# A change to a kernel

A Trainium2 kernel in raw Bass. Each change is traced through the code before it is run; then its result is given, and at the end why.

## The inputs

From the reference program:

~~~python
D_MODEL = 1024
BATCH = 1
SEQ = 512
DEPTH = 1
MEM_LEN = 256
ATT_HEADS = 16
ATT_KV_HEADS = 4
ATT_HEAD_DIM = 64
WINDOW = 128
HG_HEADS = 8
HG_DK = 128
HG_DV = D_MODEL // HG_HEADS
HG_CHUNK = 64
X_HEADS = 4
X_HEAD_DIM = D_MODEL // X_HEADS
N_GROUPS = 4
EXPERTS_PER_GROUP = 8
N_EXPERTS = N_GROUPS * EXPERTS_PER_GROUP
TOP_K = 2
EXPERT_FF = 512
EPS = 1e-6
NEG_BIG = -1e30
F_FLOOR = 1e-30
ATT_Q = ATT_HEADS * ATT_HEAD_DIM
ATT_KV = ATT_KV_HEADS * ATT_HEAD_DIM
HG_K = HG_HEADS * HG_DK
HG_V = HG_HEADS * HG_DV
IN_WIDTHS = (ATT_Q, ATT_KV, ATT_KV, HG_K, HG_K, HG_V, HG_V, D_MODEL, D_MODEL)
P_IN = ATT_Q + 2 * ATT_KV + 2 * HG_K + 2 * HG_V + 2 * D_MODEL
kernel_name = "hybrid_swa_sink_hgrn2_gated_merge_hier_moe"
_drawn_inputs = setup_inputs
def setup_inputs(seed: int = 0) -> dict:
    key = jax.random.key(seed)
    ks = jax.random.split(key, 20)
    n = jax.random.normal
    D = D_MODEL
    return {
        "x": n(ks[0], (BATCH, SEQ, D), jnp.float32),
        "mem": n(ks[1], (BATCH, MEM_LEN, D), jnp.float32),
        "mix_norm": 1.0 + 0.05 * n(ks[2], (DEPTH, D), jnp.float32),
        "w_in": n(ks[3], (DEPTH, D, P_IN), jnp.float32) * D ** -0.5,
        "b_in": 0.02 * n(ks[4], (DEPTH, P_IN), jnp.float32),
        "attn_sinks": 0.5 * n(ks[5], (DEPTH, ATT_HEADS), jnp.float32),
        "hg_lb_logits": 0.5 * n(ks[6], (DEPTH, HG_K), jnp.float32),
        "hg_out_norm": 1.0 + 0.05 * n(ks[7], (DEPTH, HG_DV), jnp.float32),
        "w_out": n(ks[8], (DEPTH, D, D), jnp.float32) * D ** -0.5,
        "cross_norm": 1.0 + 0.05 * n(ks[9], (DEPTH, D), jnp.float32),
        "mem_norm": 1.0 + 0.05 * n(ks[10], (D,), jnp.float32),
        "w_cq": n(ks[11], (DEPTH, D, D), jnp.float32) * D ** -0.5,
        "w_ckv": n(ks[12], (DEPTH, D, 2 * D), jnp.float32) * D ** -0.5,
        "w_co": n(ks[13], (DEPTH, D, D), jnp.float32) * D ** -0.5,
        "ffn_norm": 1.0 + 0.05 * n(ks[14], (DEPTH, D), jnp.float32),
        "w_router": n(ks[15], (DEPTH, D, N_GROUPS + N_EXPERTS), jnp.float32) * D ** -0.5,
        "b_router": 0.01 * n(ks[16], (DEPTH, N_GROUPS + N_EXPERTS), jnp.float32),
        "w_gate_up": n(ks[17], (DEPTH, N_EXPERTS, D, 2 * EXPERT_FF), jnp.float32) * D ** -0.5,
        "w_down": n(ks[18], (DEPTH, N_EXPERTS, EXPERT_FF, D), jnp.float32) * EXPERT_FF ** -0.5,
        "final_norm": 1.0 + 0.05 * n(ks[19], (D,), jnp.float32),
    }
def setup_inputs(seed=0):
    import zlib
    import numpy as np
    out = dict(_drawn_inputs(seed))
    spreads = {}
    factors = {'attn_sinks': 8.0,
     'cross_norm': 3.005,
     'mem_norm': 2.872,
     'ffn_norm': 2.717,
     'b_router': 6.891}
    for name, (base, spread) in spreads.items():
        noise = np.random.default_rng([zlib.crc32(name.encode()), seed]).standard_normal(out[name].shape)
        drawn = base * np.exp(spread * noise) if base else spread * noise
        out[name] = __import__('jax').numpy.asarray(drawn.astype(out[name].dtype))
    for name, factor in factors.items():
        out[name] = (out[name] * factor).astype(out[name].dtype)
    return out
~~~

## The kernel

This version passes the check below. Parts that the changes do not touch are left out, as marked.

~~~python
import numpy as np
import concourse.bass as bass
from concourse import mybir
from concourse.alu_op_type import AluOpType as ALU
from contextlib import ExitStack
F32 = mybir.dt.float32
BF16 = mybir.dt.bfloat16
I32 = mybir.dt.int32
U32 = mybir.dt.uint32
ACT = mybir.ActivationFunctionType
AX = mybir.AxisListType
P = 128
SEQ, D, MEM = 512, 1024, 256
NT, MT, KC = SEQ // P, MEM // P, D // P
HEADS, KVH, HD = 16, 4, 64
NJ = 8
XH, XD = 4, 256
NG, EPG, NE, FF = 4, 8, 32, 512
# ... lines 19 to 22 left out
LN_EXP_SET = "natural_log_exp_and_others"
SLOTS = 64
# ... lines 25 to 30 stand in the diff
PAIR_AT = (0, 7, 15)
ITEMS = 22
VALUE_AT = 14
HALF_K, HALF_T = KC // 2, SEQ // 2
class Steps:
    def __init__(self, eng, sem, turn=0, per=0):
        self.eng, self.sem, self.base, self.per, self.n = eng, sem, turn * per, per, 0
# ... lines 38 to 40 left out
    def sync(self):
        self.eng.wait_ge(self.sem, self.base + self.n)
    def link(self, ins):
        self.did(ins)
        self.sync()
# ... lines 46 to 56 left out
def build_kernel(nc, x, mem, mix_norm, w_in, b_in, attn_sinks, hg_lb_logits, hg_out_norm, w_out, cross_norm,
                 mem_norm, w_cq, w_ckv, w_co, ffn_norm, w_router, b_router, w_gate_up, w_down, final_norm, out):
    with ExitStack() as whole:
        def sb(name, shape, dt=F32, ctx=whole):
            return ctx.enter_context(nc.sbuf_tensor(name, shape, dt))
        psum = [whole.enter_context(nc.psum_tensor(f"bank{i}", [P, 512], F32)) for i in range(8)]
        ident = sb("ident", [P, P])
        ones = sb("ones", [P, P])
# ... lines 65 to 67 left out
        slot_row = sb("slot_row", [P, SLOTS])
        pass_first = sb("pass_first", [P, NT, SEQ // SLOTS - 1])
# ... lines 70 to 72 left out
            cols[:, a:b] for a, b in ((0, 60), (60, 68), (68, 76), (76, 84), (84, 92), (92, 100), (100, 101)))
        x_rows = sb("x_rows", [P, NT, D])
# ... lines 75 to 81 stand in the diff
        kv_rows = sb("kv_rows", [P, NT, D])
        k_mem, v_mem = memory_views(kv_rows)
        h_rows = kv_rows
        ring_flat = sb("ring", [P, 4, D])
        ring = ring_flat[:].rearrange("p b (k f) -> p b k f", f=P)
        weights_landed = {n: [whole.enter_context(nc.semaphore(f"{n}_landed{i}")) for i in range(WB)]
                          for n in ("gate_up_lo", "gate_up_hi", "down")}
        ring_landed = [whole.enter_context(nc.semaphore(f"ring_landed{q}")) for q in range(4)]
        mem_home, k_home = (nc.dram_tensor(n, (P, KC, MEM), F32, kind="Internal").ap() for n in ("mem_home", "k_home"))
        x_home = nc.dram_tensor("x_home", (P, NT, D), F32, kind="Internal").ap()
        x_away = whole.enter_context(nc.semaphore("x_away"))
        x_kept = nc.dram_tensor("x_kept", (P, KC, SEQ), F32, kind="Internal").ap()
        front_scope = ExitStack()
        pack = sb("pack", [P, NJ, 12], ctx=front_scope)
        swa_mask = sb("swa_mask", [P, 2 * P], ctx=front_scope)
        level_mask = sb("level_mask", [P, LEVELS, 64], ctx=front_scope)
        h_mix = sb("h_mix", [P, KC, SEQ], ctx=front_scope)
# ... lines 99 to 101 left out
        slot_at = [flat_0[n // 4][:, n % 4 * D:(n % 4 + 1) * D].rearrange("p (k f) -> p k f", f=P) for n in range(NB)]
        i_bias = flat_0[1][:, 3 * D:4 * D]
        k_dup = flat_0[2][:, 0:KVH * SEQ].rearrange("p (h t) -> p h t", t=SEQ)
        v_kv = flat_0[2][:, KVH * SEQ:KVH * SEQ + NT * KVH * HD].rearrange("p (n f) -> p n f", n=NT)
        chunk_keep, state_keys = (flat_0[2][:, n:n + SEQ] for n in (3 * D, 3 * D + SEQ))
# ... lines 107 to 110 left out
        weights_1 = [sb(f"weights_1{n}", [P, 4, D]) for n in ("lo", "hi", "down")]
        weights_2 = [sb("weights_2lo", [P, 4, D]), ring_flat, sb("weights_2down", [P, 4, D])]
# ... lines 113 to 126 left out
def setup_phase(nc, psum, v):
    g = v
    with ExitStack() as ctx:
        def sb(name, shape, dt=F32):
            return ctx.enter_context(nc.sbuf_tensor(name, shape, dt))
        def sem(name):
            return ctx.enter_context(nc.semaphore(name))
        x_t = sb("x_first", [P, KC, SEQ])
        k_mem, h_mix, ring = g["k_mem"], g["h_mix"], g["ring"]
        mem_t = sb("mem_t", [P, KC, MEM])
        x_rows = g["x_rows"]
        mem_rows = sb("mem_rows", [P, MT, D])
        squares = sb("squares", [P, D])
        diag = sb("diag", [P, NT, P])
        rstd = sb("rstd", [P, SEQ])
# ... lines 142 to 155 left out
        ident, ones = g["ident"], g["ones"]
        mem_cols, x_cols = slice(0, MT), slice(MT, MT + NT)
        block = ctx.enter_context(nc.Block())
        def row(a, b, t):
            return small_rows[a:b, :], t.rearrange("(k p) -> k p", p=P)
        row_loads = [row(60, 68, g["mix_norm"][0]), row(68, 76, g["mem_norm"]), row(0, 60, g["b_in"][0]),
                     row(76, 84, g["cross_norm"][0]), row(84, 92, g["ffn_norm"][0]),
                     row(92, 100, g["hg_lb_logits"][0]), row(100, 101, g["hg_out_norm"][0])]
# ... lines 164 to 193 left out
        def _(act):
# ... lines 195 to 200 left out
            def root(rows, n, cols, before):
                for t in range(n):
# ... lines 203 to 205 left out
                    act.activation(squares[:], rows[:, t], ACT.Square, scale=D ** -0.5,
# ... lines 207 to 221 left out
        def _(pool):
            st = Steps(pool, const)
            for t, c in ((ident, 0.0), (ones, 1.0), (g["mean_d"], 1.0 / D), (g["eps"], EPS), (g["tri"], 1.0),
# ... lines 225 to 227 left out
            st.did(pool.affine_select(out=ident[:], in_=ident[:], compare_op=ALU.not_equal, fill=1.0, base=0,
                                      pattern=[[-1, P]], channel_multiplier=1))
            st.did(pool.affine_select(out=g["tri"][:], in_=g["tri"][:], compare_op=ALU.is_gt, fill=0.0, base=0,
                                      pattern=[[1, P]], channel_multiplier=-1))
            m = g["swa_mask"]
            st.did(pool.affine_select(out=m[:], in_=m[:], compare_op=ALU.is_ge, fill=NEG, base=P,
# ... lines 234 to 240 left out
            st.did(pool.iota(g["slot_row"][:], [[1, SLOTS]], base=0, channel_multiplier=0,
                             allow_small_or_imprecise_dtypes=True))
            st.did(pool.iota(g["pass_first"][:], [[0, NT], [SLOTS, SEQ // SLOTS - 1]], base=SLOTS,
                             channel_multiplier=0, allow_small_or_imprecise_dtypes=True))
# ... lines 245 to 263 left out
        def _(pe):
# ... lines 265 to 276 left out
            def spread_rstd(tiles, value):
                pe.wait_ge(spread, value)
                for t in range(tiles):
                    mm = pe.matmul(psum[6][:, t * P:(t + 1) * P], ones[:], diag[:, t], start=True, stop=True)
# ... lines 281 to 303 left out
            for n in range(KC, BLOCKS):
                weights_in(n)
                for t in range(1 if n < KC + 2 else NT):
                    for k in range(KC):
# ... lines 308 to 310 left out
                        if n < KC + 2:
                            mm = pe.matmul(psum[n % 4][:], ring[:, n % 4, k], h_mix[:, k], **ends)
                        else:
                            mm = pe.matmul(psum[n % 4][:, t * P:(t + 1) * P], h_mix[:, k, t * P:(t + 1) * P],
# ... lines 315 to 317 left out
        def _(dve):
# ... lines 319 to 357 left out
            for k in range(KC):
                dve.wait_ge(x_got, k + 1)
                dve.scalar_tensor_tensor(h_mix[:, k], x_t[:, k], g_mix[:, k:k + 1], rstd[:], ALU.mult,
# ... lines 361 to 363 left out
            for q in range(2):
                n = KC + q
                dve.wait_ge(mm_done, n + 1)
                for u in range(2):
                    src = slice(u * HD, (u + 1) * HD)
                    for half in range(2):
                        last = dve.tensor_scalar(g["k_dup"][half * HD:(half + 1) * HD, 2 * q + u], psum[n % 4][src, :],
# ... lines 371 to 378 left out
def mixer_phase(nc, psum, g):
    ident, eps = g["ident"], g["eps"]
    with ExitStack() as ctx:
        def sb(name, shape, dt=F32, c=ctx):
            return c.enter_context(nc.sbuf_tensor(name, shape, dt))
        mix = g["mix"]
        with ExitStack() as inner:
            def t2(name, shape=(P, SEQ)):
                return [sb(f"{name}{i}", list(shape), c=inner) for i in range(2)]
            def sem(name):
                return inner.enter_context(nc.semaphore(name))
# ... lines 390 to 395 left out
            e0, e1, f1, f2 = (v_mem_flat[:, SEQ * i:SEQ * (i + 1)] for i in range(4))
            e = [e0, e1]
            s = sb("s", [P, SEQ], c=inner)
            dd = [sb(f"dd{i}", [P, SEQ], c=inner) for i in range(4)]
            e_b = sb("e_b", [P, SEQ], c=inner)
            rr = [sb(f"rr{i}", [P, SEQ], c=inner) for i in range(4)]
            ke, qe = sb("ke", [P, SEQ], c=inner), sb("qe", [P, SEQ], c=inner)
# ... lines 403 to 413 left out
            mean_v = g["mean_v"]
            h_mix = g["h_mix"]
            landed = g["win_landed"]
            items, taken, sums, joined = sem("items_done"), sem("items_taken"), sem("weight_sums"), sem("quarters_joined")
            v_ready, qkb = sem("v_ready"), sem("q_k_decay_ready")
            mem_back, k_back = sem("mem_back"), sem("k_mem_back")
            e_used = sem("e_used")
            cur, k_cur, v_cur, exps, lns, gates, prj, late = (
                sem("now_ready"), sem("k_now"), sem("v_now"), sem("gate_exp"), sem("f_ln"), sem("f_ready"),
                sem("proj_steps"), sem("att_gate_steps"))
            proj_done = sem("proj_done")
# ... lines 425 to 438 left out
            tiles = [(u, n, half) for u in range(2) for n in range(NT) for half in range(2) if n or half]
# ... lines 440 to 445 left out
            w_sums = [[flat[:, (3 * i + n) * SEQ:(3 * i + n + 1) * SEQ].rearrange("p (k f) -> p k f", f=P) for n in range(3)]
                      for i in range(2)]
            parts = [flat[:, 6 * SEQ + n * HALF_T:6 * SEQ + (n + 1) * HALF_T] for n in range(3)]
            gh = tmp[:].rearrange("p l c t -> p (l c t)")
            quarter = token_quarters(h_mix)
            t_1, t_2, t_3, t_4 = (g["h_sums"][:, i] for i in range(4))
            def both(par, pos):
# ... lines 453 to 463 left out
            def _(sp):
                win = g["w_in"][0].rearrange("(k p) f -> p k f", p=P)
                FREED = {0: 7, 1: None, 4: 14, 6: None, 2: 15, 5: 22, 3: None}
                def freed(turn, q):
                    if FREED[q]:
                        sp.wait_ge(items, ITEMS * turn + FREED[q])
                with sp.Fori(1, NJ) as j:
                    for q in FREED:
                        src = win[:, :, bass.ds(sp.snap(cols[q] + j * P), P)]
                        freed(j, q)
                        sp.dma_start(ring[q], src).then_inc(landed[q], 16)
# ... lines 475 to 480 left out
                sp.dma_start(mem_t, g["mem_home"]).then_inc(mem_back, 16)
# ... lines 482 to 487 left out
                sp.wait_ge(items, ITEMS * NJ + ITEMS + 1)
                values_in(NB)
                sp.wait_ge(ptr, 4 * NJ)
                sp.dma_start(g["k_mem"], g["k_home"]).then_inc(k_back, 16)
                sp.wait_ge(k_back, 16)
            @block.gpsimd
            def _(pool):
                def sums_of(t, par, pos):
                    a, b = (ring[q] for q in PAIRS_OF[pos])
                    n = 3 * t + pos
                    s_1, s_2, s_4 = w_sums[(par + pos) % 2]
                    low, high = slice(0, HALF_K), slice(HALF_K, KC)
                    if pos:
                        pool.wait_ge(items, ITEMS * t + ITEMS + (7 if pos == 2 else 0))
                    elif not (isinstance(t, int) and t == 0):
# ... lines 503 to 511 left out
                def join(t, par, pos, i):
                    first, second = both(par, pos)
                    half, part, read = ((first[:, 0:HALF_T], parts[0], 2), (second[:, HALF_T:], parts[2], 5),
                                        (second[:, 0:HALF_T], parts[1], 6))[i]
                    pool.wait_ge(taken, ITEMS * t + PAIR_AT[pos] + read)
                    pool.tensor_tensor(half, half, part, ALU.add).then_inc(joined, 1)
                def turn(t, par, m, kv, kvn):
# ... lines 519 to 525 left out
                    if isinstance(t, int) and t == 0:
# ... lines 527 to 538 left out
                    if not (isinstance(t, int) and t == NJ - 1):
                        sums_of(t + 1, 1 - par, 0)
                    pool.wait_ge(taken, ITEMS * t + VALUE_AT + 1)
                    pool.tensor_tensor(vh[par][:], vh[par][:],
                                       g["i_bias"][:, bass.ds(t * P, P)].unsqueeze(1).broadcast_to([P, NT, P]),
# ... lines 544 to 546 left out
                def sub(l, m, mp):
# ... lines 548 to 559 left out
                    nb = SEQ // (2 * h)
# ... lines 561 to 565 left out
            def _(pe):
                pe.sem_inc(items, ITEMS)
                def before(t, i):
                    if not (isinstance(t, int) and ITEMS * t + i < 2):
                        pe.wait_ge(taken, ITEMS * t + i - 1)
                    return psum[i % 2]
                def product(t, par, pos, i):
                    a, b = (ring[q] for q in PAIRS_OF[pos])
                    s_1, s_2, s_4 = w_sums[(par + pos) % 2]
                    high = slice(HALF_K, KC)
# ... lines 576 to 588 left out
                def values(t):
                    pe.wait_ge(landed[2], 16 * t + 16)
                    bank = before(t, VALUE_AT)
                    for tt in range(NT):
                        cs = slice(tt * P, (tt + 1) * P)
                        for k in range(KC):
                            mm = pe.matmul(bank[:, cs], h_mix[:, k, cs], ring[2][:, k], start=(k == 0), stop=(k == KC - 1))
# ... lines 596 to 623 left out
                def memory_values(n):
                    q = n % NB
                    pe.wait_ge(landed[q], 16 * (NJ + 1 + n // NB))
                    if n == 0:
                        pe.wait_ge(mem_back, 16)
# ... lines 629 to 645 left out
                def transposes(first, last):
                    for i in range(first, last):
                        u, n, half = tiles[i]
# ... lines 649 to 652 left out
                def piece(q, m, mp):
                    if q == 0:
# ... lines 655 to 659 left out
                        for u, n in units:
                            bank, c, w = score_at(u, n)
                            rows = slice(u * HD, (u + 1) * HD)
# ... lines 663 to 854 left out
            def _(dve):
# ... lines 856 to 926 left out
                def out_gate(t, par, st):
# ... lines 928 to 933 left out
                    order.ended(st.sem, st.base + st.n)
# ... lines 935 to 972 left out
                def piece(q, m, mp, k):
# ... lines 974 to 990 left out
                    if q == 1:
# ... lines 992 to 994 left out
                        order.ended(k.sem, k.base + k.n)
# ... lines 996 to 1045 left out
def cross_phase(nc, psum, g):
    ident, eps, mix = g["ident"], g["eps"], g["mix"]
    R = g["routing"]
    NR = NG + NE
    with ExitStack() as ctx:
        def sb(name, shape, dt=F32):
            return ctx.enter_context(nc.sbuf_tensor(name, shape, dt))
        def sem(name):
            return ctx.enter_context(nc.semaphore(name))
# ... lines 1055 to 1075 left out
        scores, maxed, exped, normed, turned, rows, outs, taken = (
            sem(n) for n in ("x_scores", "x_max", "x_exp", "x_probs", "x_turned", "x_rows_s", "x_out", "x_taken"))
        x_steps = sem("x_steps")
        logits_mm, rt, r_exp, counts, back, back_got, back_got_v = (
            sem(n) for n in ("logits", "route_steps", "route_exp", "places", "turned_back", "x_rows_taken", "h_rows_taken"))
# ... lines 1081 to 1089 left out
        both = ln[:, 0:NT * NE].rearrange("p (t e) -> p t e", e=NE)
# ... lines 1091 to 1119 left out
        def _(pool):
            pool.iota(rev[:], [[-1, EPG]], base=EPG, channel_multiplier=0,
                      allow_small_or_imprecise_dtypes=True).then_inc(consts, 1)
# ... lines 1123 to 1129 left out
        def _(pe):
# ... lines 1131 to 1155 left out
            def turn_probs(h):
                pe.wait_ge(normed, h + 1)
                for m in range(MT):
                    if h:
                        pe.wait_ge(rows, MT * h - MT + m + 1)
# ... lines 1161 to 1164 left out
            def values(h):
                pe.wait_ge(rows, MT * (h + 1))
# ... lines 1167 to 1175 left out
            def route_rows(n):
                pe.wait_ge(evac, 2 * KC + n + 1)
                if n == 0:
# ... lines 1179 to 1181 left out
                    pe.wait_ge(rows, MT * XH)
# ... lines 1183 to 1230 left out
            def keep_warm(n):
                for _ in range(n):
                    pe.matmul(psum[1][:], ident[:], x_t[:, 0], start=True, stop=True)
            keep_warm(9)
            pe.wait_ge(chosen, 1)
            pe.matmul(psum[0][:, 0:NE], g["tri"][:], both[:, 0], start=True, stop=True)
            pe.matmul(psum[0][:, NE:NT * NE], g["tri"][:], both[:, 1:NT], start=True, stop=False)
# ... lines 1238 to 1244 stand in the diff
            act.dma_start(x_t[:], g["x_kept"]).then_inc(x_back, 16)
            act.dma_start(w_r[:], g["w_router"][0].rearrange("(k p) f -> p k f", p=P)).then_inc(w_r_landed, 16)
# ... lines 1247 to 1255 left out
            for h in range(XH):
# ... lines 1257 to 1263 left out
                def rows_of(h):
                    for m in range(MT):
# ... lines 1266 to 1268 left out
                        act.activation(pt[h % 2][:, m], psum[4 + m][:], ACT.Copy).then_inc(rows, 1)
                rows_of(h)
            for n in range(KC):
# ... lines 1272 to 1275 left out
                for t in range(NT if n < KC - 1 else 2):
                    if n or t:
                        act.wait_ge(sq_rows, NT * n + t)
                    act.activation(squares, here[:, t], ACT.Square, scale=D ** -0.5,
# ... lines 1280 to 1293 left out
        def _(dve):
# ... lines 1295 to 1346 left out
            def rows_scaled(n):
                dve.wait_ge(back_got, n + 1)
                c = slice(n * P, (n + 1) * P)
# ... lines 1350 to 1356 left out
            for t in range(2, NT):
                here = x_rows[:, t, D - P:]
                st.link(dve.tensor_tensor_reduce(squares_v, here, here, 1.0 / D, 0.0, ALU.mult, ALU.add,
# ... lines 1360 to 1399 left out
            dve.tensor_tensor(both, sel1, sel2, ALU.add).then_inc(chosen, 1)
# ... lines 1401 to 1405 left out
            k.did(dve.tensor_tensor(R["weight_1"][:], m1[:], g1[:], ALU.mult))
            k.link(dve.tensor_tensor(t1[:], t1[:], m1[:], ALU.mult))
            k.link(dve.tensor_tensor(R["weight_2"][:], t1[:], g1[:], ALU.mult))
            dve.wait_ge(counts, 1)
            places = psum[0][:, 0:NT * NE].rearrange("p (t e) -> p t e", e=NE)
            pr = prod.rearrange("p t g e -> p t (g e)")
            far = 65536.0
# ... lines 1413 to 1418 stand in the diff
    src = g[source][0].rearrange("e (k p) f -> e p k f", p=P)[bass.ds(e, 1), :, k:k + 4, :]
    eng.dma_start(g["weights"][w][at][:], src.rearrange("o p k f -> (o p) k f")).then_inc(g["weights_landed"][name][w], 16)
# ... lines 1421 to 1423 left out
def load_down(eng, g, e, w):
    load_chunk(eng, g, e, w, "down")
def expert_phase(nc, psum, g):
    ident, h_rows = g["ident"], g["h_rows"]
    R = g["routing"]
    y_dram = nc.dram_tensor("expert_out", (NE * SEQ, D), F32, kind="Internal").ap()
    FC = FF // P
    with ExitStack() as ctx:
        def sb(name, shape, dt=F32, c=ctx):
            return c.enter_context(nc.sbuf_tensor(name, shape, dt))
        def sem(name, c=ctx):
            return c.enter_context(nc.semaphore(name))
        weights = g["weights"]
        sel = [sb(f"select{i}", [P, NT, SLOTS]) for i in range(2)]
        sel_16 = [t[:].bitcast(BF16)[:, :, 0:SLOTS] for t in sel]
        over_x = g["x_rows"][:].bitcast(BF16)
# ... lines 1440 to 1445 stand in the diff
        hh = ee
        h_t = [t[:].rearrange("p (c h s) -> p c h s", c=2, h=2) for t in ee]
        yy = [sb(f"yy{i}", [2 * SLOTS, D // 2]) for i in range(2)]
# ... lines 1449 to 1451 left out
        place, slot_no = (yy[1][:, n * NT * NE:(n + 1) * NT * NE].rearrange("p (t e) -> p t e", e=NE) for n in range(2))
        in_pass = sb("in_pass", [P, NT, SEQ // SLOTS - 1])
        at1, at2 = (sb(n, [P, NT]) for n in ("at1", "at2"))
        def whole_rows(e):
            return isinstance(e, int) and e < EARLY
        def pick(dve, e, q, at):
            return dve.tensor_tensor(sel[q][:] if whole_rows(e) else sel_16[q], g["slot_row"][:].unsqueeze(1).broadcast_to([P, NT, SLOTS]),
                                     at[:, :, bass.ds(e, 1)].broadcast_to([P, NT, SLOTS]), ALU.is_equal)
        def gather(pe, q, bank, whole=False):
            parts = [h_rows] if whole else pieces
            chosen = sel[q] if whole else sel_16[q]
            for t in range(NT):
                for i, part in enumerate(parts):
                    for half in range(2):
                        mm = pe.matmul(bank[half * SLOTS:(half + 1) * SLOTS, :], chosen[:, t],
                                       part[:, t, half * 512:(half + 1) * 512], start=(t == 0 and i == 0),
# ... lines 1468 to 1473 left out
        def gate_up(pe, q, w, bank, ks):
            for k in ks:
                k_half, c = divmod(k, KC // 2)
                halves = weights[w][k_half][:, c].rearrange("p (u h f) -> p h u f", u=2, h=2)
                for half in range(2):
                    out_rows = bank[half * SLOTS:(half + 1) * SLOTS, :].rearrange("p (u f) -> p u f", u=2)
                    mm = pe.matmul(out_rows, xg[q][:, c, k_half], halves[:, half], start=(k == 0), stop=(k == KC - 1))
# ... lines 1481 to 1487 left out
        def down(pe, q, w, bank):
            for f in range(FC):
                half, c = divmod(f, 2)
                for n in range(2):
                    mm = pe.matmul(bank[n * SLOTS:(n + 1) * SLOTS, :], h_t[q][:, c, half], weights[w][2][:, f, n * 512:(n + 1) * 512],
                                   start=(f == 0), stop=(f == FC - 1))
            return mm
        def store_halves(act, row, yy_q, stored):
            for n in range(2):
                act.dma_start(y_dram[row, n * 512:(n + 1) * 512],
                              yy_q[n * SLOTS:(n + 1) * SLOTS, :]).then_inc(stored, 16)
        with ExitStack() as inner:
# ... lines 1500 to 1502 left out
            picked, gathered, xr_got, turned, gath_got, gu_mm, ex, used, hid, dn_mm, y_got = (
                sem(n) for n in ("picked", "rows_gathered", "gathered_taken", "rows_turned", "rows_taken",
                                        "gate_up_mm", "gate_exp", "gate_steps", "hidden", "down_mm", "y_got"))
            hid_turned, hid_got = sem("hidden_turned"), sem("hidden_taken")
            table_steps, e_base_set, maxrow, maxrow_got = (
                sem(n) for n in ("table_steps", "e_base_set", "places_max", "longest_s"))
# ... lines 1509 to 1514 stand in the diff
                if not isinstance(n, int) or n > 0:
                    eng.wait_ge(s, n)
# ... lines 1517 to 1526 left out
            def sync_main(sp):
                def turn(e, q, w, i, j):
                    if not (isinstance(e, int) and e >= NE - WB):
                        sp.wait_ge(gu_mm, e + 1)
                        load_gate_up(sp, g, e + WB, w)
                    if not (isinstance(e, int) and (e < 1 or e - 1 >= NE - WB)):
# ... lines 1533 to 1538 left out
            def tensor_main(pe):
                def gather_of(e, q):
                    pe.wait_ge(picked, e + 1)
                    after(pe, xr_got, e)
                    if isinstance(e, int) and e == EARLY:
# ... lines 1544 to 1551 left out
                def hidden_of(e, q):
                    pe.wait_ge(hid, e + 1)
                    after(pe, hid_got, e - 1)
                    turn_hidden(pe, q, T[q]).then_inc(hid_turned, 1)
                def down_of(e, q, w, j):
                    pe.wait_ge(hid_got, e + 1)
                    pe.wait_ge(dn[w], 16 * j + 16)
                    after(pe, y_got, e - 1)
                    down(pe, q, w, Y[q]).then_inc(dn_mm, 1)
                def turn(e, q, w, i, j):
                    pe.wait_ge(gath_got, e + 1)
                    after(pe, hid, e - 1)
                    first = isinstance(e, int) and e == 0
# ... lines 1565 to 1570 left out
                    if not (isinstance(e, int) and e >= NE - 1):
                        rows_of(e + 1)
                    if not (isinstance(e, int) and e >= NE - 2):
# ... lines 1574 to 1582 left out
            def scalar_main(act):
                act.preload_act_table_set(LN_EXP_SET)
                def take(e, q):
                    act.wait_ge(turned, e + 1)
                    after(act, gu_mm, e - 1)
                    act.activation(xg[q][:].rearrange("p c h s -> p (c h s)"), G[:], ACT.Copy).then_inc(gath_got, 1)
                def gathered_rows(e):
                    act.wait_ge(gathered, e + 1)
                    after(act, turned, e)
# ... lines 1592 to 1602 stand in the diff
                    take_hidden(act, q, T[q]).then_inc(hid_got, 1)
                def turn(e, q, w, i, j):
                    if not (isinstance(e, int) and e == 0):
                        hidden_rows(e - 1, 1 - q)
                    act.wait_ge(gu_mm, e + 1)
                    after(act, hid, e - 1)
                    act.activation(ee[q][:], U[q][:, 0:FF // 2], ACT.Exp, scale=-1.0).then_inc(ex, 1)
                    if not (isinstance(e, int) and e == NE - 1):
                        take(e + 1, 1 - q)
                    if not (isinstance(e, int) and e >= NE - 2):
                        gathered_rows(e + 2)
                    if not (isinstance(e, int) and e == 0):
# ... lines 1615 to 1617 left out
                gathered_rows(1)
                over_experts(act, turn)
# ... lines 1620 to 1628 stand in the diff
                k.link(dve.tensor_tensor(slot_no, pl, e_base[:].unsqueeze(1).broadcast_to([P, NT, NE]), ALU.add))
                for chosen_one, row in ((R["sel1"][:], R["row_1"]), (R["sel2"][:], R["row_2"])):
# ... lines 1631 to 1634 left out
                    k.link(dve.tensor_tensor(in_pass[:], at1[:].unsqueeze(2).broadcast_to([P, NT, SEQ // SLOTS - 1]),
                                             g["pass_first"][:], ALU.is_ge))
                    k.link(dve.tensor_reduce(at1[:], in_pass[:], AX.X, ALU.add))
                    k.link(dve.scalar_tensor_tensor(at2[:], at1[:], float((NE - 1) * SLOTS), at2[:], ALU.mult, ALU.add))
                    k.link(dve.tensor_copy(row[:], at2[:]))
                k.close()
                dve.tensor_reduce(longest_f[:], R["at_slot"][:], AX.XY, ALU.max).then_inc(maxrow, 1)
# ... lines 1642 to 1647 stand in the diff
                    c = slice(c * REST, (c + 1) * REST)
                    rest = left[:]
# ... lines 1650 to 1652 left out
                    pool.wait_ge(split, 4 * n + 2)
                    pool.tensor_copy(pieces[1][:, t, c], rest).then_inc(split, 1)
# ... lines 1655 to 1660 stand in the diff
                    pick(dve, e, q, R["at_slot"]).then_inc(picked, 1)
                def turn(e, q, w, i, j):
                    more = not (isinstance(e, int) and e >= NE - 2)
                    if more:
                        choose(e + 2, q)
                    after(dve, hid_turned, e - 1)
# ... lines 1667 to 1681 left out
                dve.tensor_copy(R["longest"][:], at1[0:1, 0:1]).then_inc(longest_set, 1)
# ... lines 1683 to 1709 left out
def overflow_pass(nc, psum, g, v, ctx):
    R = g["routing"]
    xg, ee, hh, yy = (v[n][0] for n in ("xg", "ee", "hh", "yy"))
    xr = v["xr"]
    at_pass = v["at_pass"]
    pick, gather, turn_rows, gate_up, down, store_halves = (v[n] for n in (
        "pick", "gather", "turn_rows", "gate_up", "down", "store_halves"))
    turn_hidden, take_hidden, hid_turned, hid_got = (v[n] for n in ("turn_hidden", "take_hidden", "hid_turned", "hid_got"))
    FC = FF // P
    PASSES = SEQ // SLOTS - 1
    picked, gathered, xr_got, turned, got, gu_mm, ex, hid, dn_mm, y_got = (v[n] for n in (
        "picked", "gathered", "xr_got", "turned", "gath_got", "gu_mm", "ex", "hid", "dn_mm", "y_got"))
    stored, landed = v["stored"][0], {n: w[0] for n, w in g["weights_landed"].items()}
    used = ctx.enter_context(nc.semaphore("over_steps"))
    HALF = NE // 2
    LOADS = len(range(0, NE, WB))
    G, R_, U, Y, T = psum[0], psum[1], psum[2], psum[4], psum[6]
    def turns(eng, turn):
        eng.wait_ge(v["longest_set"], 1)
        n = eng.value_load(R["longest"][0:1, 0:1], min_val=0, max_val=SEQ - 1)
        with eng.If(n >= SLOTS):
            with eng.Fori(0, PASSES) as p:
                with eng.Fori(0, NE) as e:
# ... lines 1733 to 1739 stand in the diff
    def tensor_over(pe):
        def turn(p, e, n):
# ... lines 1742 to 1755 left out
    def scalar_over(act):
        def turn(p, e, n):
# ... lines 1758 to 1766 left out
            act.activation(yy[:], Y[:], ACT.Copy).then_inc(y_got, 1)
# ... lines 1768 to 1779 stand in the diff
            pick(dve, e, 0, at_pass).then_inc(picked, 1)
# ... lines 1781 to 1790 left out
def finish_phase(nc, psum, g, v, ctx):
    x_rows, eps, R = g["h_rows"], g["eps"], g["routing"]
    y_dram, y_stored = v["y_dram"], v["stored"]
    def sb(name, shape, dt=F32):
        return ctx.enter_context(nc.sbuf_tensor(name, shape, dt))
    def sem(name):
        return ctx.enter_context(nc.semaphore(name))
# ... lines 1798 to 1804 left out
    g_landed, summed, sq_done, steps, done, stored, diag_set, pe_summed = (
        sem(n) for n in ("g_landed", "summed", "sq_done", "fin_steps", "fin_done", "out_stored", "diag_set",
                         "pe_summed"))
    def sum_banks(t):
        return [psum[2 * ON_PE.index(t) + n] for n in range(2)]
    def gpsimd_last(pool):
        def rows_of(table):
            for t in range(NT):
                for y, row in ((y1, R["row_1"]), (y2, R["row_2"])):
                    pool.indirect_dma_start(out=y[:, t, :], out_offset=None, in_=table,
                                            in_offset=bass.IndirectOffsetOnAxis(ap=row[:, t:t + 1], axis=0)
                                            ).then_inc(got[t], 16)
# ... lines 1817 to 1825 stand in the diff
    def sync_last(sp):
        sp.wait_ge(v["gu_mm"], NE)
        sp.dma_start(final_g, g["final_norm"].partition_broadcast(P)).then_inc(g_landed, 16)
        for t in range(NT):
            sp.wait_ge(done, t + 1)
            sp.dma_start(g["out"][0].rearrange("(n p) d -> n p d", p=P)[t], y2[:, t]).then_inc(stored, 16)
        sp.wait_ge(stored, 16 * NT)
# ... lines 1833 to 1845 left out
    def vector_last(dve):
        k = Steps(dve, steps)
        for t in ON_PE:
            for u, w in enumerate((R["weight_1"], R["weight_2"])):
# ... lines 1850 to 1853 left out
        def total(t):
            dve.wait_ge(got[t], 32)
            k.link(dve.scalar_tensor_tensor(y1[:, t], y1[:, t], R["weight_1"][:, t:t + 1], x_rows[:, t], ALU.mult,
                                            ALU.add))
            dve.scalar_tensor_tensor(x_rows[:, t], y2[:, t], R["weight_2"][:, t:t + 1], y1[:, t], ALU.mult,
                                     ALU.add).then_inc(summed, 1)
        def scaled(t):
            dve.wait_ge(sq_done, 5 * t + 5)
            c = slice(t, t + 1)
            newton(dve, k, rf[:, c], af[:, c], ss[:, c], eps[:, 0:1])
            if t in ON_PE:
                for n, bank in enumerate(sum_banks(t)):
                    half = slice(n * 512, (n + 1) * 512)
                    last = dve.scalar_tensor_tensor(y2[:, t, half], bank[:], rf[:, c], final_g[:, half], ALU.mult,
# ... lines 1868 to 1875 left out
    def scalar_last(act):
        for t in range(NT):
            c = slice(t, t + 1)
# ... lines 1879 to 1883 left out
            for n, half in enumerate(halves):
                if t in ON_PE:
                    act.wait_ge(pe_summed, 2 * ON_PE.index(t) + n + 1)
                act.activation(sqf[:, n * 512:(n + 1) * 512], half, ACT.Square, scale=D ** -0.5,
# ... lines 1888 to 1897 left out
def kernel(**inputs):
# ... lines 1899 to 1902 left out
    for name in _INS:
        a = np.ascontiguousarray(inputs[name])
        arrays[f"in_{name}"] = a
        args.append(nc.dram_tensor(f"in_{name}", a.shape, mybir.dt.from_np(a.dtype), kind="ExternalInput").ap())
    out = nc.dram_tensor("out", (1, SEQ, D), F32, kind="ExternalOutput").ap()
# ... lines 1908 to 1910 left out
~~~

## The check

Each version is built for the chip and then run in the instruction-level simulator with its race detector on. The run must end, and the outputs must be finite and agree with the reference within bounds. A version can fail by a data race, a semaphore race, a deadlock, NaN or inf, wrong values, a read of memory that it has not written, or a refusal by the build. The simulator fills memory that was never written with NaN and refuses most reads of bytes that still belong to an earlier tile.

## Change 1, to the kernel above

~~~diff
--- before.py
+++ after.py
@@ -25,6 +25,7 @@
 NB = 7
 WB = 3
 LEVELS = 7
+FAR_ROW = 2.0 ** 20
 EARLY, REST = 6, 512
 SPLITS = NT * D // REST
 PAIRS_OF = ((0, 1), (4, 6), (3, 5))
@@ -75,7 +76,7 @@
         mix = x_rows[:].rearrange("p t d -> p (t d)").rearrange("p (j t) -> p j t", t=SEQ)
         routing = {n: sb(n, shape, dt) for n, shape, dt in (
             ("at_slot", [P, NT, NE], F32), ("sel1", [P, NT, NE], F32), ("sel2", [P, NT, NE], F32),
-            ("places", [P, NT, NE], F32),
+            ("places", [P, NT, NE], F32), ("count", [P, NE], F32),
             ("row_1", [P, NT], U32), ("row_2", [P, NT], U32),
             ("weight_1", [P, NT], F32), ("weight_2", [P, NT], F32), ("longest", [1, 1], I32))}
         weights_0 = [sb(f"weights_0{n}", [P, 4, D]) for n in ("lo", "hi", "down")]
@@ -1238,7 +1239,9 @@
             for u in range(NT - 1, 0, -1):
                 mm = pe.matmul(psum[0][:, u * NE:NT * NE], g["ones"][:], both[:, 0:NT - u], start=False, stop=(u == 1))
             mm.then_inc(counts, 1)
-            keep_warm(2)
+            for u in range(NT):
+                mm = pe.matmul(psum[2][:, 0:NE], g["ones"][:], both[:, u], start=(u == 0), stop=(u == NT - 1))
+            mm.then_inc(counts, 1)
         @block.scalar
         def _(act):
             act.preload_act_table_set(LN_EXP_SET)
@@ -1413,6 +1416,8 @@
             k.link(dve.scalar_tensor_tensor(pr, places, far, both, ALU.add, ALU.mult))
             k.did(dve.tensor_scalar(R["at_slot"][:], pr, -far, None, ALU.add))
             k.link(dve.tensor_copy(R["places"][:], places))
+            dve.wait_ge(counts, 2)
+            k.link(dve.tensor_copy(R["count"][:], psum[2][:, 0:NE]))
 CHUNKS = {"gate_up_lo": ("w_gate_up", 0, 0), "gate_up_hi": ("w_gate_up", 4, 1), "down": ("w_down", 0, 2)}
 def load_chunk(eng, g, e, w, name):
     source, k, at = CHUNKS[name]
@@ -1440,6 +1445,9 @@
         pieces = [over_x[:, 2 * i:2 * i + 2].rearrange("p a (b d) -> p (a b) d", b=2) for i in range(2)]
         pieces.append(sb("h_piece2", [P, NT, D], BF16)[:])
         left = sb("h_left", [P, REST])
+        slot_of = sb("slot_of", [P, 1])
+        row_of, row_far = sb("row_of", [P, NE]), sb("row_far", [P, NE])
+        row_at = sb("row_at", [P, NE], U32)
         xr = sb("xr", [2 * SLOTS, D // 2])
         xg = [sb(f"xg{i}", [P, KC // 2, 2, SLOTS]) for i in range(2)]
         ee = [sb(f"ee{i}", [P, FF // 2]) for i in range(2)]
@@ -1509,6 +1517,7 @@
             split, x_again = sem("rows_split"), sem("x_again")
             stored = s2("y_stored")
             longest_set = sem("longest_set")
+            slot_base_set, filled_set = sem("slot_base_set"), sem("filled_rows_set")
             G, R_, U, Y, T = psum[0], psum[1], (psum[2], psum[3]), (psum[4], psum[5]), (psum[6], psum[7])
             PAIRS = NE // 2
             def after(eng, s, n):
@@ -1592,11 +1601,8 @@
                     act.activation(xr[:], R_[:], ACT.Copy).then_inc(xr_got, 1)
                 def rows_out(e, q, i):
                     act.wait_ge(dn_mm, e + 1)
-                    after(act, stored[q], 32 * i)
+                    after(act, stored[q], 16 * i)
                     act.activation(yy[q][:], Y[q][:], ACT.Copy).then_inc(y_got, 1)
-                    row = bass.ds(act.snap(e * SLOTS) if not isinstance(e, int) else e * SLOTS, SLOTS)
-                    act.wait_ge(y_got, e + 1)
-                    store_halves(act, row, yy[q], stored[q])
                 def hidden_rows(e, q):
                     act.wait_ge(hid_turned, e + 1)
                     after(act, dn_mm, e - 1)
@@ -1620,9 +1626,15 @@
                 hidden_rows(NE - 1, 1)
                 rows_out(NE - 1, 1, PAIRS - 1)
                 for q in range(2):
-                    act.wait_ge(stored[q], 32 * PAIRS)
+                    act.wait_ge(stored[q], 16 * PAIRS)
             TABLE = 17
             def row_table(dve):
+                dve.wait_ge(slot_base_set, 4)
+                dve.tensor_scalar(row_far[:], R["count"][:], slot_of[:, 0:1], FAR_ROW, ALU.is_le, ALU.mult).then_inc(filled_set, 1)
+                dve.wait_ge(filled_set, 1)
+                dve.tensor_tensor(row_far[:], row_far[:], row_of[:], ALU.add).then_inc(filled_set, 1)
+                dve.wait_ge(filled_set, 2)
+                dve.tensor_copy(row_at[:], row_far[:]).then_inc(filled_set, 1)
                 k = Steps(dve, table_steps, 0, TABLE)
                 dve.wait_ge(e_base_set, 1)
                 pl = R["places"][:]
@@ -1642,6 +1654,12 @@
             def gpsimd_main(pool):
                 pool.iota(e_base[:], [[SLOTS, NE]], base=0, channel_multiplier=0,
                           allow_small_or_imprecise_dtypes=True).then_inc(e_base_set, 1)
+                for half in range(2):
+                    rows = slice(half * SLOTS, (half + 1) * SLOTS)
+                    pool.iota(slot_of[rows, :], [[0, 1]], base=0, channel_multiplier=1,
+                              allow_small_or_imprecise_dtypes=True).then_inc(slot_base_set, 1)
+                    pool.iota(row_of[rows, :], [[2 * SLOTS, NE]], base=half, channel_multiplier=2,
+                              allow_small_or_imprecise_dtypes=True).then_inc(slot_base_set, 1)
                 pool.wait_ge(g["x_away"], 16)
                 for n in range(SPLITS):
                     t, c = divmod(n, D // REST)
@@ -1655,6 +1673,13 @@
                     pool.wait_ge(split, 4 * n + 3)
                     pool.tensor_tensor(pieces[2][:, t, c], rest, pieces[1][:, t, c], ALU.subtract).then_inc(split, 1)
                 pool.wait_ge(split, 4 * SPLITS)
+                half_rows = y_dram.rearrange("r (h c) -> (r h) c", h=2)[0:2 * NE * SLOTS, :]
+                pool.wait_ge(filled_set, 3)
+                for e in range(NE):
+                    pool.wait_ge(y_got, e + 1)
+                    pool.indirect_dma_start(out=half_rows, out_offset=bass.IndirectOffsetOnAxis(ap=row_at[:, e:e + 1], axis=0),
+                                            in_=yy[e % 2][:], in_offset=None, bounds_check=2 * NE * SLOTS - 1,
+                                            oob_is_err=False).then_inc(stored[e % 2], 16)
             def vector_main(dve):
                 def choose(e, q):
                     after(dve, gathered, e - 1)
@@ -1733,7 +1758,7 @@
                     turn(p, e, p * NE + e)
     def sync_over(sp):
         def turn(p, e, n):
-            sp.wait_ge(stored, 32 * (n + HALF))
+            sp.wait_ge(stored, 32 * n + 16 * HALF)
             load_gate_up(sp, g, e, 0)
             load_down(sp, g, e, 0)
         turns(sp, turn)
@@ -1768,12 +1793,12 @@
             row = bass.ds(act.snap((n + NE) * SLOTS), SLOTS)
             act.wait_ge(y_got, n + NE + 1)
             store_halves(act, row, yy, stored)
-            act.wait_ge(stored, 32 * (n + HALF) + 32)
+            act.wait_ge(stored, 32 * n + 16 * HALF + 32)
         turns(act, turn)
     def vector_over(dve):
         def turn(p, e, n):
             st = Steps(dve, used, n, 5)
-            dve.wait_ge(stored, 32 * (n + HALF))
+            dve.wait_ge(stored, 32 * n + 16 * HALF)
             st.link(dve.tensor_scalar(at_pass[:, 0], g["slot_row"][:, 0:NE], 0.0, None, ALU.mult))
             st.link(dve.tensor_tensor(at_pass[:], R["at_slot"][:], g["pass_first"][:, :, bass.ds(p, 1)].broadcast_to(
                 [P, NT, NE]), ALU.subtract))
@@ -1817,9 +1842,9 @@
         pool.wait_ge(v["longest_set"], 1)
         longest = pool.value_load(R["longest"][0:1, 0:1], min_val=0, max_val=SEQ - 1)
         for q in range(2):
-            pool.wait_ge(y_stored[q], 32 * (NE // 2))
+            pool.wait_ge(y_stored[q], 16 * (NE // 2))
         with pool.If(longest >= SLOTS):
-            pool.wait_ge(y_stored[0], 32 * (NE // 2 + (SEQ // SLOTS - 1) * NE))
+            pool.wait_ge(y_stored[0], 16 * (NE // 2) + 32 * (SEQ // SLOTS - 1) * NE)
             rows_of(y_dram[:, :])
         with pool.Else():
             rows_of(y_dram[0:NE * SLOTS, :])
~~~

### Trace

1. The hunks, in order.
- `FAR_ROW = 2.0 ** 20`, a new constant.
- New routing tile `count` [P, NE] fp32.
- Cross phase, TensorE: `keep_warm(2)` is replaced by four matmuls into `psum[2][:, 0:NE]` and a second increment of `counts`.
- Cross phase, VectorE: waits `counts` 2 and copies `psum[2]` into `R["count"]`.
- New tiles `slot_of`, `row_of`, `row_far`, `row_at` (U32).
- New semaphores `slot_base_set`, `filled_set`.
- `rows_out`: the wait on `stored[q]` becomes `16 * i`; the `y_got` wait and `store_halves` leave ScalarE.
- ScalarE's final wait becomes `16 * PAIRS`; `row_table` builds `row_at`.
- GpSimd: four iotas, then 32 indirect scatters from `yy[e % 2]` to `y_dram`.
- Overflow and finish waits on `stored` are recounted.

2. Is `psum[2]` free when TensorE writes the counts? Before the new matmuls TensorE has passed `pe.wait_ge(chosen, 1)`, raised by VectorE's `tensor_tensor(both, sel1, sel2, ...)`. That sum needs the routing, which comes after the attention work of the phase. The printed VectorE read between `counts` 1 and `counts` 2 is `places = psum[0][...]`, a different bank. The other users of bank 2 in this phase are in lines left out. The group has `start=(u == 0)` and is the only printed group in the bank. The new read stands behind `dve.wait_ge(counts, 2)`, and both increments come from TensorE, whose matmuls complete in program order according to the Trainium skill, "TensorE: Matmul & The Clock Gate". The result is the token count per expert on all 128 partitions.

3. Are the new tables written before they are read? `slot_of` and `row_of` get four iotas, two per half, on start partitions 0 and 64, each adding 1 to `slot_base_set`. `dve.wait_ge(slot_base_set, 4)` needs all four. With the channel counted from the operand's start, `slot_of[p] = p % 64` and `row_of[p, e] = half + 2 * slot + 128 * e`. The Trainium skill does not say whether iota's channel is relative to the start partition. In the view `(r h) c`, row `r = 64e + slot` with half h is index `128e + 2*slot + h`, which agrees with the relative reading and with the old `store_halves` layout. The three VectorE steps chain through `filled_set` 1, 2, 3, and GpSimd waits for 3 before reading `row_at`.

4. Do the skipped rows matter? `count <= slot` gives 1.0 times 2^20 for empty slots. The largest sum, 1048576 + 4095, is below 2^24 and so exact. Those indices exceed `bounds_check` = 4095 and are skipped with `oob_is_err=False`. For count 30, slots 0 to 29 are stored and 30 to 63 skipped. The finish gathers only `row_1` and `row_2`, which name filled slots. In-range indices are unique inside one scatter. Whether the simulator objects to unwritten rows in the gather's table view is not shown by the printed lines.

5. Is `yy[q]` ordered both ways? The scatter for e waits `y_got >= e + 1`, raised only by ScalarE's copy into `yy[q]`. The next copy into that buffer, expert e + 2, waits `stored[q] >= 16 * i`. For e = 2: q = 0, i = 1, wait 16, which is the scatter of expert 0. For e = 17: q = 1, i = 8, wait 128, the scatters of 1, 3, ..., 15. For e = 31: i = 15, wait 240; the final wait is 256. A scatter on `stored[q]` cannot issue until its copy ran, and that copy waited for the previous full 16, so one DMA is in flight per semaphore and no partial counts mix.

6. Do the recounts agree? The main pass leaves 16 × 16 = 256 on each `stored[q]`. The overflow pass keeps `store_halves`, 32 per turn on `stored[0]`. Turn n = 0 waits 256 and ends at 288; the last, n = 223, ends at 256 + 7168 = 7424. The finish waits `16*16 + 32*7*32` = 7424. All constants match.

7. Can the new GpSimd waits close a cycle? GpSimd's order is: iotas, `x_away`, the split loop, `wait_ge(split, 4 * SPLITS)`, `filled_set` 3, the scatters. So no scatter issues before all SPLITS = 8 rounds finish (`split` = 32). Do those rounds need expert progress? The printed split steps wait only on `x_away` and `split`; printed are waits `4n + 2` and `4n + 3` and two increments, and the first steps of a round are left out. TensorE needs the pieces only at `e == EARLY` = 6, in a wait that is left out. ScalarE's `rows_out(2)` now needs scatter 0 and therefore the split; the printed split lines need nothing from ScalarE.

8. When does `row_table` run? This matters because scatter 0 needs `filled_set` 3. The call of `row_table` is left out. Its later lines use `slot_no`, and `place, slot_no` are views of `yy[1]`. ScalarE first writes `yy[1]` in `rows_out(1)`, where i = 0 and `after` issues no wait on `stored`. In the passing code the table therefore has to be finished before that copy, through a chain of semaphores from VectorE: the copy waits `dn_mm` 2, which needs `hid` of expert 1. VectorE instructions before that `hid` can depend at most on `y_got` 1, not on `rows_out(2)`, the first step that needs a scatter. The new lines sit at the head of `row_table`, so `filled_set` reaches 3 without any scatter, and `slot_base_set` comes from the first GpSimd instructions with no wait in front. No cycle forms.

9. Neighbours and removed waits. The removed `act.wait_ge(y_got, e + 1)` served the DMA issued by ScalarE; it moved to GpSimd with the DMA. `keep_warm(2)` carried no wait or increment. `R["count"]` is written under `k.link`, which waits for completion, in the earlier phase. The overflow stores write rows from `(n + NE) * SLOTS`, outside the first 4096 half rows that the scatters cover. `gpsimd_last` waits 256 on both semaphores before its gathers read `y_dram`. Consecutive scatters on different semaphores, e and e + 1, can be in flight together; their real rows are disjoint (128e to 128e + 127), though both declare `half_rows` as output. The Trainium skill does not say how the detector treats that.

10. Legality and space. GpSimd touches SBUF and DRAM only, and indirect DMA belongs to its queue by the Trainium skill, "DMA: Bandwidth & Descriptors". Source and destination are both fp32 with 512 elements per row. Growth per partition is 128 + 4 + 3 × 128 = 516 bytes; the total cannot be formed from the printed lines.

11. Weighing. No printed line gives a fault that is certain. The open risks, in the order met, are space or operand refusal at the build, an unseen reader of bank 2, overlapping declared outputs of neighbouring scatters, and unwritten `y_dram` rows in the gather's view. The riskiest new access is GpSimd's scatter reading `yy[e % 2]`, closed by `pool.wait_ge(y_got, e + 1)` before it and `after(act, stored[q], 16 * i)` behind it. The version is expected to pass.

Verdict before the run: it passes the check (chance of passing: 66 in 100).

### Result

The version failed with a data race.

~~~text
RaceCondition: Serialization hazard (Pool instruction with Q7 core 4 writing SBUF partitions 64-79 then Pool instruction with Q7 core 0 writing SBUF partitions 64-79): the earlier instruction is Pool instruction #344 and engine Pool is only synchronized with Pool instructions through #343 when the current instruction issues; two Q7 cores both reading, or both writing, the same 16 SBUF partitions at the same time can corrupt data and hang the Pool engine (seen on trn2 hardware). Make the Pool engine wait for the earlier instruction's completion before it issues the current one.
Earlier instruction:
I-7339 :  PL Iota out=[dt.float32@e_base_set:[[32, 128], [1, 32]]] pattern=[[64, 32]] base=0 channel_multiplier=0  update:S[e_base_set]++1
Current instruction:
I-7342 :  PL Iota out=[dt.float32@slot_of_set+64:[[1, 64], [1, 1]]] pattern=[[0, 1]] base=0 channel_multiplier=1  update:S[slot_base_set]++1
~~~

## Trying a fix

The earlier instruction, I-7339 or Pool #344, is the `e_base` iota: its pattern [[64, 32]] is `[[SLOTS, NE]]` on 128 partitions, so Q7 core 4 writes partitions 64-79. The current one, I-7342, is the change's `slot_of[rows, :]` iota at `half` = 1. Its operand starts at partition 64, so core 0 writes 64-79. Pool is synchronized only through #343, and no wait stands between the two. The increment of `e_base_set` is awaited by VectorE alone. A repair can make Pool wait for `e_base_set` 1 before the upper half. The same slip stands behind the loop: cores 0-3 write partitions 64-127 of `slot_of` and `row_of`, and the split steps on full tiles put cores 4-7 there. `x_away` does not order these iotas, so Pool also needs a wait or an explicit drain there; here it can wait for `slot_base_set` 4.

~~~diff
--- before.py
+++ after.py
@@ -1655,4 +1655,5 @@
                 pool.iota(e_base[:], [[SLOTS, NE]], base=0, channel_multiplier=0,
                           allow_small_or_imprecise_dtypes=True).then_inc(e_base_set, 1)
+                pool.wait_ge(e_base_set, 1)
                 for half in range(2):
                     rows = slice(half * SLOTS, (half + 1) * SLOTS)
@@ -1661,4 +1662,5 @@
                     pool.iota(row_of[rows, :], [[2 * SLOTS, NE]], base=half, channel_multiplier=2,
                               allow_small_or_imprecise_dtypes=True).then_inc(slot_base_set, 1)
+                pool.wait_ge(slot_base_set, 4)
                 pool.wait_ge(g["x_away"], 16)
                 for n in range(SPLITS):
~~~

The first wait completes #344 before a core changes its partitions, and the second completes all four new iotas before the split loop. Both await increments that Pool itself has already issued, with totals 1 and 4, so neither can deadlock. No space is added. What remains is a fault hidden behind this one: neighbouring scatters on different semaphores both declare `half_rows`, and the detector may call that a write race. That keeps the chance moderate. Chance of passing: 62 in 100.

The patched version passed the check.

The run confirms that the two waits close the race, and it reports no second fault, neither on bank 2 nor on neighbouring scatters sharing `half_rows`; the patched version was not run on a chip. The patch cures the fault and keeps the whole change. The first wait also holds the two lower-half iotas, which need none, so their overlap with the `e_base` iota is given up. The message reports only the first overlap; the second, behind the iota loop, is read from the code. No run tested either wait alone.

## Why change 1 failed

The deciding rule comes from the message: two different cores must not both read, or both write, the same 16 partitions at once, even in different tensors. The Trainium skill, "GPSIMD Engine Reference", agrees that consecutive Pool instructions are no barrier between cores. On trn2 the overlap has been seen to corrupt data and hang the engine; whether the cores meet depends on timing. Before the change, the printed Pool instructions after the `e_base` iota there cover all 128 partitions, with the same mapping.

The trace in hindsight. Step 3 noted "four iotas, two per half, on start partitions 0 and 64" but checked only their values and VectorE's wait on `slot_base_set`, and not their order against other GpSimd instructions. Step 9, "Neighbours and removed waits", never visited the iotas, and step 8 cited "no wait in front" only as proof against a cycle. The skill's warning on consecutive Pool instructions pointed there.

Step 11's "No printed line gives a fault that is certain" is false. Its choice of the scatter reading `yy[e % 2]` as the riskiest new access was also wrong, since the fault lay in the new iotas, which its list of open risks left out. The counts of steps 5, 6 and 10 (128, 240, 256, 7424, 516) hold. The patched version leaves the bank 2 lines, the scatters' shared `half_rows` and the gather's table view as the change made them, and it passed, so none of these open risks was a fault for the check.

To carry over. When the operands of two GpSimd compute instructions start at different partitions, count the cores from each start. Where different cores both read, or both write, the same 16 partitions, check that GpSimd waits for the earlier instruction's completion before it issues the later one. The checker compares cores and partitions, so using different tensors does not close the question.
